# A change to a kernel

A Trainium2 kernel in Tile. Each change is traced through the code before it is run; then its result is given, and at the end why.

## The inputs

From the reference program:

~~~python
D_MODEL = 1024
BATCH = 1
SEQ = 256
DEPTH = 2
CHUNK = 64
D_MIX = D_MODEL
CONV_GROUPS = 8
CONV_GROUP_DIM = 64
W_CONV = CONV_GROUPS * CONV_GROUP_DIM
CONV_K = 3
LRU_HEADS = 8
LRU_HEAD_DIM = 64
W_LRU = LRU_HEADS * LRU_HEAD_DIM
LRU_CONV_K = 4
RG_C = 8.0
D_IN_TOT = 3 * W_CONV + 2 * W_LRU
D_FF = 3584
N_EXPERTS = 8
TOP_K = 2
N_DENSE = (DEPTH + 1) // 2
N_MOE = DEPTH // 2
EPS = 1e-6
kernel_name = "hybrid_shortconv_rglru_moe_trunk"
_drawn_inputs = setup_inputs
def setup_inputs(seed: int = 0) -> dict:
    key = jax.random.key(seed)
    ks = jax.random.split(key, 24)
    f32 = jnp.float32
    nrm = lambda k, shape, fan_in: jax.random.normal(k, shape, f32) * (fan_in ** -0.5)
    u = jax.random.uniform(ks[11], (DEPTH, W_LRU), f32, minval=0.9, maxval=0.999)
    a0 = u ** (1.0 / RG_C)
    lam = jnp.log(a0) - jnp.log1p(-a0)
    return {
        "x": jax.random.normal(ks[0], (BATCH, SEQ, D_MODEL), f32),
        "norm_mix": 1.0 + 0.02 * jax.random.normal(ks[1], (DEPTH, D_MODEL), f32),
        "norm_ffn": 1.0 + 0.02 * jax.random.normal(ks[2], (DEPTH, D_MODEL), f32),
        "norm_final": 1.0 + 0.02 * jax.random.normal(ks[3], (D_MODEL,), f32),
        "w_in": nrm(ks[4], (DEPTH, D_MODEL, D_IN_TOT), D_MODEL),
        "conv_w": nrm(ks[5], (DEPTH, CONV_K, W_CONV), CONV_K),
        "lru_conv_w": nrm(ks[6], (DEPTH, LRU_CONV_K, W_LRU), LRU_CONV_K),
        "lru_conv_b": 0.02 * jax.random.normal(ks[7], (DEPTH, W_LRU), f32),
        "lru_wa": nrm(ks[8], (DEPTH, LRU_HEADS, LRU_HEAD_DIM, LRU_HEAD_DIM), LRU_HEAD_DIM),
        "lru_ba": 0.02 * jax.random.normal(ks[9], (DEPTH, W_LRU), f32),
        "lru_wx": nrm(ks[10], (DEPTH, LRU_HEADS, LRU_HEAD_DIM, LRU_HEAD_DIM), LRU_HEAD_DIM),
        "lru_bx": 0.02 * jax.random.normal(ks[12], (DEPTH, W_LRU), f32),
        "lru_lambda": lam,
        "w_out": nrm(ks[13], (DEPTH, D_MIX, D_MODEL), D_MIX),
        "ffn_w_gate": nrm(ks[14], (N_DENSE, D_MODEL, D_FF), D_MODEL),
        "ffn_w_up": nrm(ks[15], (N_DENSE, D_MODEL, D_FF), D_MODEL),
        "ffn_w_down": nrm(ks[16], (N_DENSE, D_FF, D_MODEL), D_FF),
        "w_router": nrm(ks[17], (N_MOE, D_MODEL, N_EXPERTS), D_MODEL),
        "moe_w_gate": nrm(ks[18], (N_MOE, N_EXPERTS, D_MODEL, D_FF), D_MODEL),
        "moe_w_up": nrm(ks[19], (N_MOE, N_EXPERTS, D_MODEL, D_FF), D_MODEL),
        "moe_w_down": nrm(ks[20], (N_MOE, N_EXPERTS, D_FF, D_MODEL), D_FF),
    }
def setup_inputs(seed=0):
    import zlib
    import numpy as np
    out = dict(_drawn_inputs(seed))
    spreads = {}
    factors = {'norm_final': 8.996, 'lru_ba': 26.99, 'lru_bx': 8.0}
    for name, (base, spread) in spreads.items():
        noise = np.random.default_rng([zlib.crc32(name.encode()), seed]).standard_normal(out[name].shape)
        drawn = base * np.exp(spread * noise) if base else spread * noise
        out[name] = __import__('jax').numpy.asarray(drawn.astype(out[name].dtype))
    for name, factor in factors.items():
        out[name] = (out[name] * factor).astype(out[name].dtype)
    return out
~~~

## The kernel

This version passes the check below. Parts that the changes do not touch are left out, as marked.

~~~python
from contextlib import ExitStack
import concourse.bass as bass
import concourse.tile as tile
from concourse import mybir
from concourse._compat import with_exitstack
F32 = mybir.dt.float32
F16 = mybir.dt.float16
I32 = mybir.dt.int32
AF = mybir.ActivationFunctionType
OP = mybir.AluOpType
PSUM = bass.MemoryType.PSUM
P = 128
T = 256
D = 1024
KD = D // P
NE = 8
NG = 14
CAP = 80
EPS = 1e-6
SX = 16.0
SY = 4.0
SW = 256.0
IN_SCALE = 1.0 / (SX * SW)
OUT_SCALE = 1.0 / (SY * SW)
RAW = 11
PAIRS = 5
SPLIT = 9
MOE = 28 + 3 * NG
SPARE = (("gw", "ig"), ("a", "th"), ("cs", "r"))
LEAD = (7.0, 3.0)
FIRST_SPARE = MOE + 9 + RAW
TOGETHER = FIRST_SPARE + len(SPARE)
_SMALL = {}
_n = 0
for _name, _w in (("nm", 16), ("nf", 16), ("nl", 8), ("cw", 24), ("lw", 32), ("lb", 8), ("ba", 8),
                  ("bx", 8), ("lam", 8), ("wr", 64)):
    _SMALL[_name] = (_n, _n + _w)
    _n += _w
NSMALL = _n
NORMS = 40
@with_exitstack
def trunk(ctx: ExitStack, tc: tile.TileContext, x, w, we, small, gates, last, out):
    nc = tc.nc
    V, S, PE, G = nc.vector, nc.scalar, nc.tensor, nc.gpsimd
    const = ctx.enter_context(tc.tile_pool(name="const", bufs=1))
    rawp = ctx.enter_context(tc.tile_pool(name="rawp", bufs=PAIRS))
    spl = ctx.enter_context(tc.tile_pool(name="spl", bufs=SPLIT))
    wk = ctx.enter_context(tc.tile_pool(name="wk", bufs=1))
    pp = ctx.enter_context(tc.tile_pool(name="pp", bufs=4, space=PSUM))
    def t4(n, shape=(P, 4, T), dt=F32, **kw):
        return wk.tile(list(shape), dt, name=n, tag=n, **kw)
    def mm(shape=(P, 2, T), dt=F32):
        return pp.tile(list(shape), dt, name="mm", tag="mm", bufs=4)
    def acc(shape=(P, 2, T), dt=F32):
        return pp.tile(list(shape), dt, name="acc", tag="acc", bufs=4)
    xT = t4("xT", (P, KD, T))
    for k in range(0, KD, 2):
        nc.sync.dma_start(xT[:, k:k + 2], x[:, k:k + 2])
    sm = const.tile([P, NSMALL], F32, name="sm")
    nc.sync.dma_start(sm[:, :NORMS], small[:, :NORMS])
    par = {n: sm[:, a:b] for n, (a, b) in _SMALL.items()}
    raw, parts = {}, {}
    state = {"loaded": 0, "split": 0, "experts": False}
    NT = MOE + 3 * NG * NE
    def load(upto):
        while state["loaded"] < min(upto, NT, NT if state["experts"] else FIRST_SPARE):
            i = state["loaded"]
            at = i - FIRST_SPARE
            if 0 <= at < len(SPARE):
                raw[i] = [(slice(j * 1024, (j + 1) * 1024), t4(n, (P, 1024))) for j, n in enumerate(SPARE[at])]
            else:
                t = space(i)
                raw[i] = [(sl, t[:, sl]) for sl in pieces(i)]
            if i >= TOGETHER and i + 1 < NT - 2:
                raw[i + 1] = [(slice(0, 2048), space(i + 1))]
                nc.sync.dma_start(state["pair"], we[(i - MOE + 1) // 2].rearrange("p h c -> p (h c)"))
                state["loaded"] += 2
                continue
            for sl, t in raw[i]:
                nc.sync.dma_start(t, (w[i] if i < MOE else we[(i - MOE + 1) // 2][:, (i - MOE + 1) % 2])[:, sl])
            state["loaded"] += 1
    def space(i):
        if i == MOE + 18:
            return state["half"][:, :2048]
        if i == MOE + 19:
            return t4("extra", (P, 2048))
        k = (i + (i >= TOGETHER)) % 2
        if k == 0:
            state["pair"] = rawp.tile([P, 4096], F32, name="raw")
        if i == MOE + 4:
            state["half"] = state["pair"]
        return state["pair"][:, k * 2048:(k + 1) * 2048]
    def pieces(i):
        n = 2 if i in (0, NT - 2, NT - 1) else 1
        return [slice(j * 2048 // n, (j + 1) * 2048 // n) for j in range(n)]
    def split_pieces(r, t, step=2048):
        for sl, src in r:
            n = sl.stop - sl.start
            for k in range(0, n, step):
                to = slice(sl.start + k, sl.start + min(k + step, n))
                yield t[:, 0, to], t[:, 1, to], src[:, k:min(k + step, n)]
    def heads(r, t, step=2048):
        for hi, _, src in split_pieces(r, t, step):
            S.activation(hi, src, AF.Copy, scale=SW)
    def tails(r, t, step=2048):
        for hi, lo, src in split_pieces(r, t, step):
            V.scalar_tensor_tensor(lo, src, SW, hi, op0=OP.mult, op1=OP.subtract)
    def split_tile(i, r):
        t = spl.tile([P, 2, 2048], F16, name="hl")
        for piece in split_pieces(r, t):
            hi, lo, src = piece
            S.activation(hi, src, AF.Copy, scale=SW)
            V.scalar_tensor_tensor(lo, src, SW, hi, op0=OP.mult, op1=OP.subtract)
        parts[i] = [t[:, 0], t[:, 1]]
    def whole(i):
        return i >= MOE and ((i - MOE) % 6 == 5 or i == FIRST_SPARE)
    def split(upto):
        while state["split"] < min(upto, NT):
            i = state["split"]
            load(i + 1)
            if whole(i):
                parts[i] = [t[:, k:k + D] for _, t in raw.pop(i) for k in range(0, t.shape[1], D)]
            else:
                split_tile(i, raw.pop(i))
            state["split"] += 1
            load(i + 1 + RAW)
    def gate_weights(l):
        t = t4("gw", (P, 2, 4, P))
        nc.sync.dma_start(t, gates[:, l])
        return t
    load(3)
    nc.sync.dma_start(sm[:, NORMS:], small[:, NORMS:])
    load(4)
    gw = {0: gate_weights(0)}
    load(RAW)
    jp = const.tile([P, P], I32, name="jp")
    G.iota(jp, pattern=[[1, P]], base=0, channel_multiplier=-1)
    identf = const.tile([P, P], F32, name="identf")
    V.tensor_scalar(identf, jp, 0.0, None, op0=OP.is_equal)
    onesf = const.tile([P, 1], F32, name="onesf")
    V.memset(onesf, 1.0)
    early = const.tile([P, 1], F32, name="early")
    S.activation(early, onesf, AF.Sqrt)
    nsp = const.tile([P, 8], F32, name="nsp")
    psp = const.tile([P, 8], F32, name="psp")
    lws = const.tile([P, 32], F32, name="lws")
    wrg = const.tile([P, KD, NE], F32, name="wrg")
    def constants():
        lam = par["lam"]
        lt = const.tile([P, 6, 8], F32, name="lt")
# ... lines 151 to 169 left out
    def squares(ssq, sqs):
        V.tensor_tensor(sqs[0], sqs[0], sqs[1], op=OP.add)
        V.tensor_tensor(sqs[0][:, 0:2], sqs[0][:, 0:2], sqs[0][:, 2:4], op=OP.add)
        V.tensor_tensor(ssq, sqs[0][:, 0], sqs[0][:, 1], op=OP.add)
    def rows(sqs):
        ms = acc((P, 2))
        for n, sq in enumerate(sqs):
            for c in range(2):
                PE.matmul(ms[:, c:c + 1], sq[:, c * P:(c + 1) * P], onesf, start=(n == 0 and c == 0),
                          stop=(n == len(sqs) - 1), skip_group_check=True)
        sd = wk.tile([P, 2], F32, name="sd", bufs=2)
        r = wk.tile([P, 2], F32, name="rn", bufs=2)
        V.tensor_scalar(sd, ms, 1.0 / (D * SX * SX), EPS / (SX * SX), op0=OP.mult, op1=OP.add)
        S.activation(sd, sd, AF.Sqrt)
        V.reciprocal(r, sd)
        return r, sd
    def spread(cols, o):
        for c in range(2):
            PE.transpose(o[:, c * P:(c + 1) * P], cols[:, c:c + 1].to_broadcast([P, P]), identf)
    def limited(sd):
        sdl = wk.tile([P, 2], F32, name="sdl", bufs=2)
        rl = wk.tile([P, 2], F32, name="rl", bufs=2)
        V.tensor_scalar(sdl, sd, 1.0 / (8.0 * SX), None, op0=OP.max)
        V.reciprocal(rl, sdl)
        o = mm((P, T))
        spread(rl, o)
        rs = wk.tile([P, T], F32, name="rs", bufs=2)
        S.activation(rs, o, AF.Copy)
        nrm["rs"], nrm["sdl"] = rs, sdl
    def chunk(h, k, gcol, scale):
        xs = wk.tile([P, T], F32, name="xs", bufs=2)
        V.scalar_tensor_tensor(xs, xT[:, k], gcol[:, k:k + 1], scale, op0=OP.mult, op1=OP.mult)
        S.activation(h[:, 0, k], xs, AF.Copy)
        V.tensor_tensor(h[:, 1, k], xs, h[:, 0, k], op=OP.subtract)
    def first_norm(gcol):
        sqs = [t4("uc"), t4("ge")]
        for k in range(KD):
            S.activation(sqs[k // 4][:, k % 4], xT[:, k], AF.Square)
            if k % 2:
                V.tensor_tensor(sqs[k // 4][:, k % 4], sqs[k // 4][:, k % 4 - 1], sqs[k // 4][:, k % 4], op=OP.add)
# ... lines 210 to 217 left out
    def residual(accs, gcol):
# ... lines 219 to 225 left out
        def sums():
            ssq = wk.tile([P, T], F32, name="ssq")
            squares(ssq, sqs)
            r, sd = rows([ssq])
            q = wk.tile([P, 2], F32, name="q", bufs=2)
            V.scalar_tensor_tensor(q, r, IN_SCALE, nrm["sdl"], op0=OP.mult, op1=OP.mult)
            got["q"], got["sd"] = q, sd
        def finish():
            o = acc((P, T))
            spread(got["q"], o)
            nrm["rr"] = wk.tile([P, T], F32, name="rr", bufs=2)
            S.activation(nrm["rr"], o, AF.Copy)
            return got["sd"]
        return h, sums, finish
    def both(row):
        return row[:, None, :].to_broadcast([P, 2, T])
    def mm3(o, wt, cols, a_hi, a_lo, start, stop):
        PE.matmul(o, wt[0][:, cols], a_hi, start=start, stop=False, skip_group_check=True)
        PE.matmul(o, wt[0][:, cols], a_lo, start=False, stop=False, skip_group_check=True)
        PE.matmul(o, wt[1][:, cols], a_hi, start=False, stop=stop, skip_group_check=True)
    pos = {"t": 0}
    def take(n=1):
        i = pos["t"]
        pos["t"] += n
        return list(range(i, i + n))
    def proj(h, look):
        (i,) = take()
        split(i + 1)
        wt = parts.pop(i)
        o = mm()
        for k in range(KD):
            for c in range(2):
                mm3(o[:, c], wt, slice(k * 256 + c * P, k * 256 + (c + 1) * P), h[:, 0, k], h[:, 1, k],
                    start=(k == 0 and c == 0), stop=(k == KD - 1))
        split(i + 1 + look)
        return o
    def mixer(l, h, sums, finish, later):
# ... lines 263 to 296 left out
        if rr is not None:
            rr2 = wk.tile([P, T], F32, name="rr2")
            V.tensor_tensor(rr2, rr, rr, op=OP.mult)
        cs = t4("cs")
        def c_gate(s):
            o = proj(h, 2)
            sl = slice(2 * s, 2 * s + 2)
            if rr is not None:
                V.tensor_tensor(cs[:, sl], o, both(rr2), op=OP.mult)
            else:
                S.activation(cs[:, sl], o, AF.Copy, scale=IN_SCALE * IN_SCALE)
# ... lines 308 to 330 left out
        yb = wk.tile([P, 2, 4, T], F16, name="yb", tag="ge")
# ... lines 332 to 347 left out
        yc = wk.tile([P, 2, 4, T], F16, name="yc", tag="cs")
# ... lines 349 to 356 left out
        for n, kk in enumerate((4, 6, 0, 2)):
# ... lines 358 to 363 left out
            for q, d in order:
                y, k = (yb, kk + q - 4) if kk >= 4 else (yc, kk + q)
                mm3(accs[d // 2][:, d % 2], wt, slice(q * D + d * P, q * D + (d + 1) * P), y[:, 0, k], y[:, 1, k],
                    start=(n == 0 and q == 0 and d % 2 == 0), stop=(n == 3 and q == 1))
            split(i + 3)
        return accs
    def gate_up(ig, iu, h, n, between=None):
        if isinstance(iu, int) and iu < MOE:
            split(iu + 1)
        wts = [parts.pop(ig), parts.pop(iu)]
        if 4 * n <= 512:
            banks = [mm((P, 2, 2, n))]
            o = [[banks[0][:, a, c] for c in range(2)] for a in range(2)]
            first = {(0, 0)}
        else:
            banks = [mm((P, 2, n)) for _ in range(2)]
            o = [[banks[c][:, a] for c in range(2)] for a in range(2)]
            first = {(0, 0), (0, 1)}
        for a in range(2):
            for k in range(KD):
                for c in range(2):
                    mm3(o[a][c], wts[a], slice(k * 256 + c * P, k * 256 + (c + 1) * P), h(0, k), h(1, k),
                        start=(k == 0 and (a, c) in first), stop=(k == KD - 1))
            if a == 0 and between is not None:
                between()
        return banks
    def hidden(banks, n, hd, rr=None, tags=("ssq", "rr2")):
        for b, bank in enumerate(banks):
            if rr is not None:
                gu = wk.tile([P, 2, T], F32, name="gu", tag=("uc", "ge")[b])
                V.tensor_tensor(gu, bank, both(rr), op=OP.mult)
                bank, scale, sg, hf = gu, 1.0, gu[:, 0], gu[:, 1]
            else:
                shape = list(bank.shape[:1]) + list(bank.shape[2:])
                scale = IN_SCALE
                sg, hf = [wk.tile(shape, F32, name=f"sg{i}", tag=t) for i, t in enumerate(tags)]
            S.activation(sg, bank[:, 0], AF.Silu, scale=scale)
            if hd.dtype == F32:
                V.scalar_tensor_tensor(hd, bank[:, 1], scale * SY * SW, sg, op0=OP.mult, op1=OP.mult)
                continue
            V.scalar_tensor_tensor(hf, bank[:, 1], scale * SY, sg, op0=OP.mult, op1=OP.mult)
            sl = slice(0, 2) if len(banks) == 1 else b
            S.activation(hd[:, 0, sl], hf, AF.Copy)
            V.tensor_tensor(hd[:, 1, sl], hf, hd[:, 0, sl], op=OP.subtract)
        return hd
    def ffn(l, h, sums, finish, later):
        hh = lambda part, k: h[:, part, k]
        accs = []
        def down(g, i, hd):
            split(i + 1)
            wt = parts.pop(i)
            if g == 0:
                accs.extend(acc() for _ in range(4))
            order = [(c, d) for c in range(2) for d in range(KD)]
            if g == NG - 1:
                order = [(c, d) for d in range(KD) for c in range(2)]
            for c, d in order:
                mm3(accs[d // 2][:, d % 2], wt, slice(c * D + d * P, c * D + (d + 1) * P), hd[:, 0, c], hd[:, 1, c],
                    start=(g == 0 and c == 0 and d % 2 == 0), stop=(g == NG - 1 and c == 1))
        def space(g):
            return wk.tile([P, 2, 2, T], F16, name="hd", tag=("cs", "a", "th")[g % 3])
        waiting = []
        for g in range(NG):
            ig, iu, idn = take(3)
            banks = gate_up(ig, iu, hh, T, finish if g == 1 else None)
            split(idn + 1 + 3)
            if g == 0:
                sums()
                held = (banks, idn)
                continue
            if g == 1:
                waiting.append((0, held[1], hidden(held[0], T, space(0), nrm["rr"])))
                later()
            hd = hidden(banks, T, space(g), nrm["rr"])
            waiting.append((g, idn, hd))
            if 0 < g < NG - 1:
                down(*waiting.pop(0))
        while waiting:
            down(*waiting.pop(0))
        return accs
    def moe(l, accs, extra_load):
        base = pos["t"]
        state["experts"] = True
        split(MOE + 8)
        load(FIRST_SPARE + len(SPARE))
        gcol = par["nf"][:, l * 8:(l + 1) * 8]
        B = lambda n, *s, dt=F32: wk.tile([P, *s], dt, name=n)
        half = D // 2
        def yts(c, q):
            return xT[:, 4 * q + c:4 * q + c + 3:2]
        hg = wk.tile([P, 2, 2, D], F16, name="hg", tag="h")
        lg, slot, sel = B("lg", 2, NE), B("slot", 2, NE), B("sel", 2, NE, dt=F16)
        rS = B("rS", 2)
        def another(i, step):
            t = spl.tile([P, 2, 2048], F16, name="hl")
            parts[i] = [t[:, 0], t[:, 1]]
            return list(split_pieces(raw.pop(i), t, step))
        def head(piece):
            S.activation(piece[0], piece[2], AF.Copy, scale=SW)
        def tail(piece):
            V.scalar_tensor_tensor(piece[1], piece[2], SW, piece[0], op0=OP.mult, op1=OP.subtract)
        def routing():
            for piece in another(MOE + 8, 1024):
                head(piece)
                tail(piece)
            ninth = another(MOE + 9, 1024)
            logit = mm((P, 2, NE))
            ssq = wk.tile([P, T], F32, name="ssq")
            xg = [t4("uc"), t4("ge")]
            sqs = {}
            def residual_chunk(d):
                V.scalar_tensor_tensor(xT[:, d], accs[d // 2][:, d % 2], OUT_SCALE, xT[:, d], op0=OP.mult, op1=OP.add)
                for c in range(2):
                    PE.matmul(logit[:, c], xT[:, d, c * P:(c + 1) * P], wrg[:, d], start=(d == 0 and c == 0),
                              stop=(d == KD - 1), skip_group_check=True)
            def square(d):
                sqs[d] = ssq if d == 0 else wk.tile([P, T], F32, name="sq", tag=("xs", "rs", "rr")[d % 3], bufs=2)
                S.activation(sqs[d], xT[:, d], AF.Square)
            def weighted(a, b):
                for d in range(a, b):
                    S.activation(xg[d // 4][:, d % 4], xT[:, d], AF.Copy, scale=gcol[:, d:d + 1])
            def add(d):
                V.tensor_tensor(ssq, ssq, sqs[d], op=OP.add)
            for p in range(4):
                for d in (2 * p, 2 * p + 1):
                    residual_chunk(d)
                for d in (2 * p, 2 * p + 1):
                    square(d)
                for d in (2 * p - 2, 2 * p - 1):
                    if d > 0:
                        add(d)
                if p < 2:
                    weighted(2 * p, 2 * p + 2)
            weighted(4, 8)
            for d in (6, 7):
                add(d)
            above, same = B("above", 2, NE, NE), B("same", 2, NE, NE)
            rk, sd = B("rk", 2, NE), wk.tile([P, 2], F32, name="sd", bufs=2)
            ms = acc((P, 2))
            for c in range(2):
                PE.matmul(ms[:, c:c + 1], ssq[:, c * P:(c + 1) * P], onesf, start=(c == 0), stop=True,
                          skip_group_check=True)
            V.tensor_copy(lg, logit)
# ... lines 507 to 518 left out
            def turn(q, c):
                tr = turned[q, c] = (acc if (q, c) == (1, 1) else mm)((P, half))
                for z in range(4):
                    PE.transpose(tr[:, z * P:(z + 1) * P], xg[q][:, z, c * P:(c + 1) * P], identf)
                S.activation(hg[:, c, 0, q * half:(q + 1) * half], tr, AF.Copy, scale=rS[:, c:c + 1])
            def rest(q, c):
                sl = slice(q * half, (q + 1) * half)
                V.scalar_tensor_tensor(hg[:, c, 1, sl], turned[q, c], rS[:, c:c + 1], hg[:, c, 0, sl], op0=OP.mult,
                                       op1=OP.subtract)
# ... lines 528 to 538 left out
            for q in range(2):
                gather_products(0, q)
                gather_parts(0, q)
            for c in range(2):
                rest(1, c)
            for q in range(2, 4):
                gather_products(0, q)
                gather_parts(0, q)
            for piece in ninth:
                head(piece)
                tail(piece)
            S.activation(B("warm", 1), identf[:, 0:1], AF.Silu)
            load(MOE + 10 + RAW + len(SPARE))
        lists, got, hes = {}, {}, {}
        def gather_lists(e):
            lists[e] = wk.tile([P, 2, CAP], F16, name="oh", tag="rs", bufs=2)
            for c in range(2):
                V.tensor_scalar(lists[e][:, c], iota1, slot[:, c, e:e + 1], None, op0=OP.is_equal)
            hes[e] = wk.tile([P, KD, 2, CAP], F16, name="he", tag=("uc", "ge")[e % 2])
        def gather_products(e, q):
            o = got[e, q] = mm((P, 2, 2, CAP))
            for z in range(2):
                k = 2 * q + z
                for part in range(2):
                    for c in range(2):
                        PE.matmul(o[:, z, part], hg[:, c, part, k * P:(k + 1) * P], lists[e][:, c],
                                  start=(z == 0 and part == 0 and c == 0), stop=(c == 1), skip_group_check=True)
        def gather_parts(e, q):
            S.activation(hes[e][:, 2 * q:2 * q + 2], got.pop((e, q)), AF.Copy)
        comb = B("comb", 2, NE)
        def softmax():
            mx, ex, sv = B("mx", 2), B("ex", 2, NE), B("sv", 2)
            V.tensor_reduce(mx, lg, axis=mybir.AxisListType.X, op=OP.max)
            V.tensor_tensor(ex, lg, mx[:, :, None].to_broadcast([P, 2, NE]), op=OP.subtract)
            for c in range(2):
                V.tensor_scalar(ex[:, c], ex[:, c], rS[:, c:c + 1], 1.0 / SX, op0=OP.mult, op1=OP.mult)
            S.activation(ex, ex, AF.Exp)
            V.tensor_tensor(ex, ex, sel, op=OP.mult)
            V.tensor_reduce(sv, ex, axis=mybir.AxisListType.X, op=OP.add)
            V.reciprocal(sv, sv)
            V.tensor_scalar(sv, sv, 1.0 / SY, None, op0=OP.mult)
            V.tensor_tensor(comb, ex, sv[:, :, None].to_broadcast([P, 2, NE]), op=OP.mult)
        most, mx1, mxi, each = B("most", NE), B("mx1", 1), B("mxi", 1, dt=I32), B("each", NE, dt=I32)
        def lengths():
            total = mm((P, NE))
            for c in range(2):
                PE.matmul(total, onesq, sel[:, c], start=(c == 0), stop=(c == 1))
            V.tensor_copy(most, total)
            V.tensor_reduce(mx1, most, axis=mybir.AxisListType.X, op=OP.max)
            V.tensor_copy(mxi, mx1)
            V.tensor_copy(each, most)
        def turn_back(q):
            o = mm((P, 2, T))
            for c in range(2):
                for z in range(2):
                    PE.transpose(o[:, c, z * P:(z + 1) * P], xT[:, 2 * q + z, c * P:(c + 1) * P], identf)
            S.activation(xT[:, 2 * q:2 * q + 2], o, AF.Copy)
        sgt, back = {}, {}
        def scatter_turn(e):
            back[e] = mm((CAP, T))
            for c in range(2):
                PE.matmul(back[e][:, c * P:(c + 1) * P], lists[e][:, c], identh, start=(c == 0), stop=(c == 1),
                          skip_group_check=True)
        def scatter_copy(e):
            sgt[e] = wk.tile([CAP, T], F16, name="sgt", tag="rr", bufs=2)
            S.activation(sgt[e], back.pop(e), AF.Copy)
        steps = [(e, g) for e in range(NE) for g in range(NG)]
        eaccs = {}
        def down(e, g, i, hd):
            wt = parts.pop(i)
            if g == 0:
                eaccs[e] = [acc((CAP, half)) for _ in range(2)]
            if whole(i):
                for c in range(2):
                    for q in range(2):
                        PE.matmul(eaccs[e][q], hd[:, c], wt[c][:, q * half:(q + 1) * half], start=(g == 0 and c == 0),
                                  stop=(g == NG - 1 and c == 1), skip_group_check=True)
                return
            for c in range(2):
                for part, wpart in ((0, 0), (0, 1), (1, 0)):
                    for q in range(2):
                        PE.matmul(eaccs[e][q], hd[:, part, c], wt[wpart][:, c * D + q * half:c * D + (q + 1) * half],
                                  start=(g == 0 and c == 0 and part == 0 and wpart == 0),
                                  stop=(g == NG - 1 and c == 1 and part == 1), skip_group_check=True)
        def evacuate(e):
            ye = wk.tile([CAP, 2, D], F16, name="ye", tag="r")
            for q in range(2):
                sl = slice(q * half, (q + 1) * half)
                S.activation(ye[:, 0, sl], eaccs[e][q], AF.Copy, scale=OUT_SCALE * SY)
                V.scalar_tensor_tensor(ye[:, 1, sl], eaccs[e][q], OUT_SCALE * SY, ye[:, 0, sl], op0=OP.mult,
                                       op1=OP.subtract)
            return ye
        def combine(e, ye, c=None):
            for c in range(2) if c is None else (c,):
                for q in range(2):
                    o = mm((P, half))
                    for part in range(2):
                        PE.matmul(o, sgt[e][:, c * P:(c + 1) * P], ye[:, part, q * half:(q + 1) * half],
                                  start=(part == 0), stop=(part == 1))
                    V.scalar_tensor_tensor(yts(c, q), o.rearrange("p (n t) -> p n t", n=2), comb[:, c, e:e + 1],
                                           yts(c, q), op0=OP.mult, op1=OP.add)
        todo = {"heads": MOE + 10, "tails": MOE + 10, "n": 9}
        halves = {}
        def next_heads():
            while todo["heads"] < NT and whole(todo["heads"]):
                i = todo["heads"]
                parts[i] = [t[:, k:k + D] for _, t in raw.pop(i) for k in range(0, t.shape[1], D)]
                todo["heads"] += 1
            i = todo["heads"]
            if i == NT:
                return
            todo["heads"] += 1
            t = spl.tile([P, 2, 2048], F16, name="hl")
            halves[i] = (raw.pop(i), t)
            heads(*halves[i])
            parts[i] = [t[:, 0], t[:, 1]]
        def next_tails():
            while todo["tails"] < NT and whole(todo["tails"]):
                todo["tails"] += 1
            i = todo["tails"]
            if i == NT:
                return
            todo["tails"] += 1
            todo["n"] += 1
            tails(*halves.pop(i))
            load(i + 1 + RAW + len(SPARE))
        def groups():
            ready = None
            for n, (e, g) in enumerate(steps):
                ig, iu, idn = take(3)
                he = hes[e]
                bank = gate_up(ig, iu, lambda part, k: he[:, k, part], CAP)[0]
                if ready is not None and n > 1:
                    combine(*ready, c=(g - 1))
                    if g == 2:
                        ready = None
                if g == 4:
                    scatter_turn(e)
                if n == 10:
                    lengths()
                if e == 0 and 10 <= g < 14:
                    turn_back(g - 10)
                if 8 <= g < 12 and e + 1 < NE:
                    gather_products(e + 1, g - 8)
                if n:
                    down(*before)
                used = sum(not whole(i) for i in range(MOE, iu + 1))
                lead = LEAD[0] + (LEAD[1] - LEAD[0]) * n / (len(steps) - 1)
                k = max(1 if n == 0 else 0, used + int(lead) - todo["n"])
                sg, hf = [wk.tile([P, 2, CAP], F32, name=f"sg{j}", tag=t) for j, t in enumerate(("ssq", "rr2"))]
                hd = wk.tile([P, 2, CAP] if whole(idn) else [P, 2, 2, CAP], F32 if whole(idn) else F16, name="hdm",
                             tag="xs", bufs=2)
                for j in range(k + 2):
                    if j < k:
                        next_heads()
                    if j == 0:
                        S.activation(sg, bank[:, 0], AF.Silu, scale=IN_SCALE)
                    if j < k:
                        next_tails()
                    if j == 0:
                        V.scalar_tensor_tensor(hd if whole(idn) else hf, bank[:, 1],
                                               IN_SCALE * SY * (SW if whole(idn) else 1.0), sg, op0=OP.mult,
                                               op1=OP.mult)
                    if j == 1 and not whole(idn):
                        S.activation(hd[:, 0], hf, AF.Copy)
                        V.tensor_tensor(hd[:, 1], hf, hd[:, 0], op=OP.subtract)
                if n and before[1] == NG - 1:
                    ready = (before[0], evacuate(before[0]))
                if g == 4:
                    scatter_copy(e)
                if n == 12:
                    softmax()
                if g == 7 and e + 1 < NE:
                    gather_lists(e + 1)
                if 8 <= g < 12 and e + 1 < NE:
                    gather_parts(e + 1, g - 8)
                if n == 13:
                    counts["longest"] = nc.values_load(mxi[0:1, 0:1], min_val=0, max_val=T)
                if e == NE - 1 and g == 0:
                    extra_load()
                before = (e, g, idn, hd)
            return before
        counts = {}
# ... lines 722 to 725 left out
        with tc.If(longest > CAP):
# ... lines 727 to 729 left out
            h = spl.tile([P, 2, KD, T], F16, name="hall", tag="hl")
            for c in range(2):
                for k in range(KD):
                    o = mm((P, 2, P))
                    for part in range(2):
                        PE.matmul(o[:, part], hg[:, c, part, k * P:(k + 1) * P], identh, start=(part == 0),
                                  stop=(part == 1), skip_group_check=True)
                    S.activation(h[:, :, k, c * P:(c + 1) * P], o, AF.Copy)
            hh = lambda part, k: h[:, part, k]
            def all_tokens(e):
                banks = gate_up(("spill", 0), ("spill", 1), hh, T)
                hd = hidden(banks, T, wk.tile([P, 2, 2, T], F16, name="hds", tag="gw"), tags=("uc", "ge"))
                wt = parts.pop(("spill", 2))
                for c in range(2):
                    for q in range(2):
                        o = mm((P, half))
                        for z in range(2):
                            for n, (part, wpart) in enumerate(((0, 0), (0, 1), (1, 0))):
                                PE.matmul(o, hd[:, part, z, c * P:(c + 1) * P],
                                          wt[wpart][:, z * D + q * half:z * D + (q + 1) * half],
                                          start=(z == 0 and n == 0), stop=(z == 1 and n == 2))
                        V.scalar_tensor_tensor(yts(c, q), o.rearrange("p (n t) -> p n t", n=2), over[:, c, e:e + 1],
                                               yts(c, q), op0=OP.mult, op1=OP.add)
            for e in range(NE):
                count = nc.values_load(each[0:1, e:e + 1], min_val=0, max_val=T)
                with tc.If(count > CAP):
                    with tc.For_i(0, NG // 2, 1) as pair:
                        for n in range(6):
                            r = rawp.tile([P, 4096], F32, name="raw")
                            at = pair * 3 + (e * NG * 3 // 2 + (n + 1) // 2)
                            nc.sync.dma_start(r[:, :2048], we[bass.ds(at, 1), :, (n + 1) % 2].rearrange("o p c -> (o p) c"))
                            split_tile(("spill", n % 3), [(slice(0, 2048), r[:, :2048])])
                            if n % 3 == 2:
                                all_tokens(e)
        ready = B("ready", 1)
        S.activation(ready, xT[:, 0, 0:1], AF.Square)
        S.activation(ready, ready, AF.Sqrt)
        down(*before)
        combine(NE - 1, evacuate(NE - 1))
        return yts
    def routing_constants():
        V.tensor_scalar(upto, jp, 0.0, None, op0=OP.is_ge)
        V.memset(onesq, 1.0)
        V.tensor_scalar(identh, jp, 0.0, None, op0=OP.is_equal)
        G.iota(earlier, pattern=[[1, NE], [-1, NE]], base=0, channel_multiplier=0, allow_small_or_imprecise_dtypes=True)
        V.tensor_scalar(earlier, earlier, 0.0, None, op0=OP.is_gt)
        G.iota(iota1, pattern=[[1, CAP]], base=1, channel_multiplier=0, allow_small_or_imprecise_dtypes=True)
    upto = const.tile([P, P], F16, name="upto")
    onesq = const.tile([P, P], F16, name="onesq")
    identh = const.tile([P, P], F16, name="identh")
    earlier = const.tile([P, NE, NE], F32, name="earlier")
    iota1 = const.tile([P, CAP], F32, name="iota1")
    late = {}
    def gl_load():
        late["gl"] = t4("cs", (P, D))
        nc.sync.dma_start(late["gl"], last.partition_broadcast(P))
    nm, nf = par["nm"], par["nf"]
    h, sd = first_norm(nm[:, 0:8])
    V.tensor_scalar(lws, par["lw"], IN_SCALE, None, op0=OP.mult)
    def later0(sd):
        constants()
        limited(sd)
    accs = mixer(0, h, None, lambda: sd, later0)
    h, sums, finish = residual(accs, nf[:, 0:8])
    def later1():
        routing_constants()
        limited(nrm["sd1"])
    def finish1():
        nrm["sd1"] = finish()
    gw[1] = gate_weights(1)
# ... lines 800 to 803 left out
    gl = late["gl"]
    half = D // 2
    fs = wk.tile([P, 2, 2], F32, name="fs")
    fr = wk.tile([P, 2], F32, name="fr")
    for c in range(2):
        for q in range(2):
            junk = t4(("a", "th")[q], (P, half))
            S.activation(junk.rearrange("p (n t) -> p n t", n=2), yts(c, q), AF.Square, accum_out=fs[:, c, q:q + 1])
        V.tensor_tensor(fr[:, c:c + 1], fs[:, c, 0:1], fs[:, c, 1:2], op=OP.add)
        V.tensor_scalar(fr[:, c:c + 1], fr[:, c:c + 1], 1.0 / D, EPS, op0=OP.mult, op1=OP.add)
        S.activation(fr[:, c:c + 1], fr[:, c:c + 1], AF.Sqrt)
        V.reciprocal(fr[:, c:c + 1], fr[:, c:c + 1])
        ot = t4(("uc", "ge")[c], (P, D))
        for q in range(2):
            sl = slice(q * half, (q + 1) * half)
            V.tensor_tensor(ot[:, sl].rearrange("p (n t) -> p n t", n=2), yts(c, q),
                            gl[:, sl].rearrange("p (n t) -> p n t", n=2), op=OP.mult)
        for q in range(2):
            sl = slice(q * half, (q + 1) * half)
            if q == 0:
                S.activation(ot[:, sl], ot[:, sl], AF.Copy, scale=fr[:, c:c + 1])
            else:
                V.tensor_scalar(ot[:, sl], ot[:, sl], fr[:, c:c + 1], None, op0=OP.mult)
            nc.sync.dma_start(out[c * P:(c + 1) * P, sl], ot[:, sl])
def _stream(np, inputs):
    f = lambda n: np.ascontiguousarray(inputs[n], dtype=None)
    w_in, w_out = f("w_in"), f("w_out")
    tiles = []
    def mix(l):
        a = w_in[l].reshape(KD, P, 5, 2, 256)[:, :, [3, 4, 0, 2, 1]]
        tiles.append(a.transpose(2, 3, 1, 0, 4).reshape(10, P, 2048))
        b = w_out[l].reshape(4, 2, P, D)[[2, 3, 0, 1]]
        tiles.append(b.transpose(0, 2, 1, 3).reshape(4, P, 2048))
    def swiglu(to, wg, wu, wd):
        n = wg.shape[0]
        a = [m.reshape(n, KD, P, NG, 256).transpose(0, 3, 2, 1, 4).reshape(n, NG, 1, P, 2048) for m in (wg, wu)]
        a.append(wd.reshape(n, NG, 2, P, D).transpose(0, 1, 3, 2, 4).reshape(n, NG, 1, P, 2048))
        to.append(np.concatenate(a, axis=2).reshape(n * NG * 3, P, 2048))
    mix(0)
    swiglu(tiles, f("ffn_w_gate"), f("ffn_w_up"), f("ffn_w_down"))
# ... lines 844 to 848 left out
    return np.concatenate(tiles, axis=0), experts.reshape(-1, 2, P, 2048).transpose(0, 2, 1, 3)
# ... lines 850 to 864 left out
    w, we = _stream(np, inputs)
    return {"x": x, "w": w, "we": we, "small": small, "gates": gates, "last": a("norm_final")}
def kernel(**inputs):
# ... lines 868 to 872 left out
    for name, v in _layout(np, inputs).items():
        v = np.ascontiguousarray(v)
        arrays[f"in_{name}"] = v
        args.append(nc.dram_tensor(f"in_{name}", v.shape, mybir.dt.from_np(v.dtype), kind="ExternalInput").ap())
    args.append(nc.dram_tensor("out_0", (T, D), F32, kind="ExternalOutput").ap())
# ... lines 878 to 882 left out
~~~

## The check

Each version is built for the chip and then run in the instruction-level simulator with its race detector on. The run must end, and the outputs must be finite and agree with the reference within bounds. A version can fail by a data race, a semaphore race, a deadlock, NaN or inf, wrong values, a read of memory that it has not written, or a refusal by the build. The simulator fills memory that was never written with NaN and refuses most reads of bytes that still belong to an earlier tile. Tile gives a tile its slot at its first write; tiles of one tag take their slots in the order in which the code first writes them, while other ready work may be reordered; a deadlock over slots is found when the kernel is built.

## Change 1, to the kernel above

~~~diff
--- before.py
+++ after.py
@@ -29,7 +29,7 @@
 SPARE = (("gw", "ig"), ("a", "th"), ("cs", "r"))
 LEAD = (7.0, 3.0)
 FIRST_SPARE = MOE + 9 + RAW
-TOGETHER = FIRST_SPARE + len(SPARE)
+TOGETHER = MOE + 59
 _SMALL = {}
 _n = 0
 for _name, _w in (("nm", 16), ("nf", 16), ("nl", 8), ("cw", 24), ("lw", 32), ("lb", 8), ("ba", 8),
@@ -43,7 +43,6 @@
     nc = tc.nc
     V, S, PE, G = nc.vector, nc.scalar, nc.tensor, nc.gpsimd
     const = ctx.enter_context(tc.tile_pool(name="const", bufs=1))
-    rawp = ctx.enter_context(tc.tile_pool(name="rawp", bufs=PAIRS))
     spl = ctx.enter_context(tc.tile_pool(name="spl", bufs=SPLIT))
     wk = ctx.enter_context(tc.tile_pool(name="wk", bufs=1))
     pp = ctx.enter_context(tc.tile_pool(name="pp", bufs=4, space=PSUM))
@@ -62,34 +61,53 @@
     raw, parts = {}, {}
     state = {"loaded": 0, "split": 0, "experts": False}
     NT = MOE + 3 * NG * NE
+    spaces = [(wk.tile([P, 4096], F32, name=f"raw{j}"), h) for j in range(PAIRS) for h in range(2)]
+    spaces.append((wk.tile([P, 2048], F32, name="raw"), 0))
+    taken = {}
+    def space(i):
+        mate = taken.get(i - 1)
+        better = [s for s in spaces if mate and s[0] is mate[0]] if (i - MOE) % 2 == 0 else             [(t, h) for t, h in spaces if (t, 1 - h) in spaces]
+        t, h = taken[i] = (better or spaces)[0]
+        spaces.remove((t, h))
+        return t[:, h * 2048:(h + 1) * 2048]
+    def pairs():
+        return [t for t, h in spaces if h == 0 and (t, 1) in spaces]
+    def release(i):
+        if i in taken:
+            spaces.append(taken.pop(i))
+    def load_spare():
+        for at, names in enumerate(SPARE):
+            i = FIRST_SPARE + at
+            raw[i] = [(slice(j * 1024, (j + 1) * 1024), t4(n, (P, 1024))) for j, n in enumerate(names)]
+            for sl, t in raw[i]:
+                nc.sync.dma_start(t, source(i)[:, sl])
+    def source(i):
+        return w[i] if i < MOE else we[(i - MOE + 1) // 2][:, (i - MOE + 1) % 2]
     def load(upto):
         while state["loaded"] < min(upto, NT, NT if state["experts"] else FIRST_SPARE):
             i = state["loaded"]
-            at = i - FIRST_SPARE
-            if 0 <= at < len(SPARE):
-                raw[i] = [(slice(j * 1024, (j + 1) * 1024), t4(n, (P, 1024))) for j, n in enumerate(SPARE[at])]
+            if i == FIRST_SPARE:
+                state["loaded"] += len(SPARE)
+                continue
+            if i >= TOGETHER and (i - MOE) % 2 and i + 1 < NT - 2 and (pairs() or len(raw) > 3):
+                if not pairs():
+                    return
+                t = pairs()[0]
+                for h in range(2):
+                    taken[i + h] = (t, h)
+                    spaces.remove((t, h))
+                    raw[i + h] = [(slice(0, 2048), t[:, h * 2048:(h + 1) * 2048])]
+                nc.sync.dma_start(t, we[(i - MOE + 1) // 2].rearrange("p h c -> p (h c)"))
+                state["loaded"] += 2
+                continue
+            elif not spaces:
+                return
             else:
                 t = space(i)
                 raw[i] = [(sl, t[:, sl]) for sl in pieces(i)]
-            if i >= TOGETHER and i + 1 < NT - 2:
-                raw[i + 1] = [(slice(0, 2048), space(i + 1))]
-                nc.sync.dma_start(state["pair"], we[(i - MOE + 1) // 2].rearrange("p h c -> p (h c)"))
-                state["loaded"] += 2
-                continue
             for sl, t in raw[i]:
-                nc.sync.dma_start(t, (w[i] if i < MOE else we[(i - MOE + 1) // 2][:, (i - MOE + 1) % 2])[:, sl])
+                nc.sync.dma_start(t, source(i)[:, sl])
             state["loaded"] += 1
-    def space(i):
-        if i == MOE + 18:
-            return state["half"][:, :2048]
-        if i == MOE + 19:
-            return t4("extra", (P, 2048))
-        k = (i + (i >= TOGETHER)) % 2
-        if k == 0:
-            state["pair"] = rawp.tile([P, 4096], F32, name="raw")
-        if i == MOE + 4:
-            state["half"] = state["pair"]
-        return state["pair"][:, k * 2048:(k + 1) * 2048]
     def pieces(i):
         n = 2 if i in (0, NT - 2, NT - 1) else 1
         return [slice(j * 2048 // n, (j + 1) * 2048 // n) for j in range(n)]
@@ -122,6 +140,7 @@
                 parts[i] = [t[:, k:k + D] for _, t in raw.pop(i) for k in range(0, t.shape[1], D)]
             else:
                 split_tile(i, raw.pop(i))
+                release(i)
             state["split"] += 1
             load(i + 1 + RAW)
     def gate_weights(l):
@@ -442,10 +461,10 @@
             down(*waiting.pop(0))
         return accs
     def moe(l, accs, extra_load):
-        base = pos["t"]
         state["experts"] = True
         split(MOE + 8)
-        load(FIRST_SPARE + len(SPARE))
+        load(NT)
+        load_spare()
         gcol = par["nf"][:, l * 8:(l + 1) * 8]
         B = lambda n, *s, dt=F32: wk.tile([P, *s], dt, name=n)
         half = D // 2
@@ -466,6 +485,7 @@
             for piece in another(MOE + 8, 1024):
                 head(piece)
                 tail(piece)
+            release(MOE + 8)
             ninth = another(MOE + 9, 1024)
             logit = mm((P, 2, NE))
             ssq = wk.tile([P, T], F32, name="ssq")
@@ -481,7 +501,7 @@
                 S.activation(sqs[d], xT[:, d], AF.Square)
             def weighted(a, b):
                 for d in range(a, b):
-                    S.activation(xg[d // 4][:, d % 4], xT[:, d], AF.Copy, scale=gcol[:, d:d + 1])
+                    G.tensor_scalar(xg[d // 4][:, d % 4], xT[:, d], gcol[:, d:d + 1], None, op0=OP.mult)
             def add(d):
                 V.tensor_tensor(ssq, ssq, sqs[d], op=OP.add)
             for p in range(4):
@@ -492,9 +512,9 @@
                 for d in (2 * p - 2, 2 * p - 1):
                     if d > 0:
                         add(d)
-                if p < 2:
-                    weighted(2 * p, 2 * p + 2)
-            weighted(4, 8)
+                weighted(2 * p, 2 * p + 2)
+                if p > 1:
+                    head(ninth[p - 2])
             for d in (6, 7):
                 add(d)
             above, same = B("above", 2, NE, NE), B("same", 2, NE, NE)
@@ -545,10 +565,10 @@
                 gather_products(0, q)
                 gather_parts(0, q)
             for piece in ninth:
-                head(piece)
                 tail(piece)
+            release(MOE + 9)
             S.activation(B("warm", 1), identf[:, 0:1], AF.Silu)
-            load(MOE + 10 + RAW + len(SPARE))
+            load(NT)
         lists, got, hes = {}, {}, {}
         def gather_lists(e):
             lists[e] = wk.tile([P, 2, CAP], F16, name="oh", tag="rs", bufs=2)
@@ -605,6 +625,11 @@
         steps = [(e, g) for e in range(NE) for g in range(NG)]
         eaccs = {}
         def down(e, g, i, hd):
+            products(e, g, i, hd)
+            if whole(i):
+                release(i)
+                load(NT)
+        def products(e, g, i, hd):
             wt = parts.pop(i)
             if g == 0:
                 eaccs[e] = [acc((CAP, half)) for _ in range(2)]
@@ -661,7 +686,8 @@
             todo["tails"] += 1
             todo["n"] += 1
             tails(*halves.pop(i))
-            load(i + 1 + RAW + len(SPARE))
+            release(i)
+            load(NT)
         def groups():
             ready = None
             for n, (e, g) in enumerate(steps):
@@ -688,17 +714,28 @@
                 sg, hf = [wk.tile([P, 2, CAP], F32, name=f"sg{j}", tag=t) for j, t in enumerate(("ssq", "rr2"))]
                 hd = wk.tile([P, 2, CAP] if whole(idn) else [P, 2, 2, CAP], F32 if whole(idn) else F16, name="hdm",
                              tag="xs", bufs=2)
+                if n == 0:
+                    tenth = another(todo["heads"], 1024)
+                    for piece in tenth:
+                        head(piece)
                 for j in range(k + 2):
-                    if j < k:
+                    if j < k and n:
                         next_heads()
                     if j == 0:
                         S.activation(sg, bank[:, 0], AF.Silu, scale=IN_SCALE)
-                    if j < k:
+                    if j < k and n:
                         next_tails()
+                    elif j < k:
+                        tail(tenth[0])
                     if j == 0:
                         V.scalar_tensor_tensor(hd if whole(idn) else hf, bank[:, 1],
                                                IN_SCALE * SY * (SW if whole(idn) else 1.0), sg, op0=OP.mult,
                                                op1=OP.mult)
+                    if j == 0 and n == 0:
+                        tail(tenth[1])
+                        release(todo["tails"])
+                        todo.update(heads=todo["heads"] + 1, tails=todo["tails"] + 1, n=todo["n"] + 1)
+                        load(NT)
                     if j == 1 and not whole(idn):
                         S.activation(hd[:, 0], hf, AF.Copy)
                         V.tensor_tensor(hd[:, 1], hf, hd[:, 0], op=OP.subtract)
@@ -750,15 +787,16 @@
                                           start=(z == 0 and n == 0), stop=(z == 1 and n == 2))
                         V.scalar_tensor_tensor(yts(c, q), o.rearrange("p (n t) -> p n t", n=2), over[:, c, e:e + 1],
                                                yts(c, q), op0=OP.mult, op1=OP.add)
+            spill = [t[:, h * 2048:(h + 1) * 2048] for t, h in spaces[:3]]
             for e in range(NE):
                 count = nc.values_load(each[0:1, e:e + 1], min_val=0, max_val=T)
                 with tc.If(count > CAP):
                     with tc.For_i(0, NG // 2, 1) as pair:
                         for n in range(6):
-                            r = rawp.tile([P, 4096], F32, name="raw")
+                            r = spill[n % 3]
                             at = pair * 3 + (e * NG * 3 // 2 + (n + 1) // 2)
-                            nc.sync.dma_start(r[:, :2048], we[bass.ds(at, 1), :, (n + 1) % 2].rearrange("o p c -> (o p) c"))
-                            split_tile(("spill", n % 3), [(slice(0, 2048), r[:, :2048])])
+                            nc.sync.dma_start(r, we[bass.ds(at, 1), :, (n + 1) % 2].rearrange("o p c -> (o p) c"))
+                            split_tile(("spill", n % 3), [(slice(0, 2048), r)])
                             if n % 3 == 2:
                                 all_tokens(e)
         ready = B("ready", 1)
~~~

### Trace

1. The hunks, in order.
 - `TOGETHER` goes from 93 (70+9+11+3) to `MOE + 59` = 129.
 - Pool `rawp` (5 slots of 16 KiB) goes.
 - A list `spaces` of `wk` tiles `raw0`..`raw4` with halves h, plus a `raw` tile of 8 KiB, with `taken`, `space`, `pairs`, `release`, `load_spare` and `source`. `load` takes from that list and may return early; the old `space` with `half` and `extra` goes.
 - `split` releases a tile after `split_tile`.
 - `moe`: `load(NT)` and `load_spare()`; `release(MOE + 8)`; `weighted` moves to GpSimd; heads of `ninth` move earlier; `release(MOE + 9)`.
 - `down` wraps `products`, then releases whole tiles. `next_tails` releases. For n == 0 the tenth tile is split in two pieces.
 - The spill path uses `spaces[:3]`.

2. Space. Old: `rawp` 5 × 16 KiB = 80 KiB plus `extra` 8 KiB = 88 KiB per partition. New: tags `raw0`..`raw4` at 16 KiB and `raw` at 8 KiB, bufs=1, again 88 KiB. The total does not grow.

3. The construction of the list. The line is `spaces = [(wk.tile([P, 4096], F32, name=f"raw{j}"), h) for j in range(PAIRS) for h in range(2)]`. The element expression is evaluated for every (j, h). For j=0, h=0 it calls `wk.tile` and gives tile A0; for j=0, h=1 it calls `wk.tile` again and gives another tile, B0. So ten 4096-wide tiles are made, two per name, not five shared by two halves.
 The tag follows the name: `groups` asks for tag `ssq` and shares that slot with `wk.tile(..., name="ssq")` elsewhere. So A0 and B0 have one tag, `raw0`, and pool `wk` has `bufs=1`. They have one slot between them, in which A0 must be released before B0 gets it.

4. Which tile of weights lands in which of them? i=0: `(0 - 70) % 2 == 0`, `taken.get(-1)` is None, `better` is empty, so `spaces[0]` = (A0, 0). It is written by two DMAs, as `pieces(0)` gives two halves. i=1: odd, so `better` asks for `(t, 1 - h) in spaces`; if tiles compare by identity, no pair has both halves and `better` is empty, so `spaces[0]` = (B0, 1). B0 is first written in [2048:4096], by the DMA of weight tile 1. If they compare otherwise, `better` could differ in choice, but every B tile is still a separate allocation that has to be first written for 11 tiles to be held.
 On the identity reading i=2..9 take A1, B1, ..., A4, B4, and i=10 takes `raw`. After `load(RAW)` all eleven entries are in use.

5. Is A0 finished before B0's first write can be needed? `split(1)`, called by the first `proj`, runs `split_tile(0, ...)`, then `release(0)`, which only appends (A0, 0) to the Python list; it tells Tile nothing. Then `load(12)` reaches i=11, where `space(11)` returns the only entry, (A0, 0). So A0 is written again by the DMA of tile 11, read again by `split_tile(11, ...)`, appended again, and so on. One A0 object keeps accessors through the dense feed-forward part. Tile's release of A0 depends on all its accessors, so the slot stays with A0 until the last of them.

6. Does that close a cycle? The DMA of tile 1 writes B0 and needs A0's release. A0's release needs at least the split of tile 11 (`S.activation(hi, src, ...)` into a new `hl` tile). Tag `hl` has `SPLIT` = 9 slots, and its tiles are first written in code order: tile 0 first, tile 1 second, tile 11 twelfth. The split of tile 1 reads B0, so its `hl` tile cannot be first written before B0 is loaded; tile 11's `hl` tile comes after it in that order. So tile 11's split waits on tile 1's load, and tile 1's load waits on A0's release, which waits on tile 11's split. Nothing on the page breaks this loop. Besides, the ninth-slot limit alone makes tile 11 wait for the release of an earlier `hl` tile, which the projection matmuls must read first.
 The same holds for `raw1` to `raw4`. The weights are not reachable by another path: `proj` pops `parts` for i=1 on every run.

7. Could tracing stop earlier, with a Python error? In the dense part `split(i)` releases i before `load(i + 1 + RAW)`, so one entry is free at each trip. At the last trips of `split(MOE + 8)`, tile 75 is whole (5 % 6 == 5) and keeps its entry; `load` then returns on `not spaces`. `load_spare` fills `raw[90..92]`, and the loop skips those at `i == FIRST_SPARE`. At i ≥ 129, `pairs()` is empty on the identity reading, so odd tiles wait until `len(raw)` ≤ 3 and then load singly; `raw` still refills, since `load(NT)` follows each tail and each whole product. Tracing looks able to reach the scheduler.

8. The remaining places.
 - `G.tensor_scalar` reads `xT` and `gcol` and writes `xg`, all SBUF; the Trainium skill bars GpSimd from PSUM.
 - `head(ninth[p - 2])` for p=2,3 touches `ninth[0]` and `ninth[1]`: with step 1024 a 2048-wide tile gives two pieces, and the heads precede `tail(piece)`.
 - For n=0, `another(todo["heads"], 1024)` pops tile 80 (10 % 6 = 4, not whole), with `used` = 2, `lead` = 7 and `todo["n"]` = 9. So k = max(1, 0) = 1, and both tails run at j=0.
 - `wk` spill entries are read in order through the DMA's own writes. Lines of `routing` are partly left out and nothing here rests on them.

9. Weighing. The double allocation per name gives a slot cycle on every schedule, met when slots are assigned, before any value is computed. It needs no timing coincidence, and slot cycles are found at build, which is a deadlock and not a space refusal, since the bytes fit. The remaining doubt is whether a pool call with a repeated name could hand back the same tile; nothing printed says so, and repeated names such as `rs` and `sd` get fresh tiles elsewhere. The forecast is a deadlock over the `raw0`..`raw4` slots.

Verdict before the run: it deadlocks (chance of passing: 5 in 100).

### Result

The version deadlocked.

~~~text
DeadlockException: Deadlock detected!
Tile raw0_75 (needed by I-87, InstDMACopy from kernel.py::109) is waiting for a slot of tag 'raw0' (without tag= or offset=, a tile's tag is its name) of pool 'wk' (bufs=1); all of that tag's slots are held by raw0_74.
Tile raw1_77 (needed by I-90, InstDMACopy from kernel.py::109) is waiting for a slot of tag 'raw1' (without tag= or offset=, a tile's tag is its name) of pool 'wk' (bufs=1); all of that tag's slots are held by raw1_76.
Tile raw2_79 (needed by I-94, InstDMACopy from kernel.py::109) is waiting for a slot of tag 'raw2' (without tag= or offset=, a tile's tag is its name) of pool 'wk' (bufs=1); all of that tag's slots are held by raw2_78.
Tile raw3_81 (needed by I-96, InstDMACopy from kernel.py::109) is waiting for a slot of tag 'raw3' (without tag= or offset=, a tile's tag is its name) of pool 'wk' (bufs=1); all of that tag's slots are held by raw3_80.
Tile raw4_83 (needed by I-98, InstDMACopy from kernel.py::109) is waiting for a slot of tag 'raw4' (without tag= or offset=, a tile's tag is its name) of pool 'wk' (bufs=1); all of that tag's slots are held by raw4_82.
Tile gw_1110 (needed by I-1111, InstDMACopy from kernel.py::148) is waiting for a slot of tag 'gw' (without tag= or offset=, a tile's tag is its name) of pool 'wk' (bufs=1); all of that tag's slots are held by gw_91.
If the tiles on a line above must be live at the same time, raise bufs= for their tag or give some of them another tag.
  line 916, in kernel: with tile.TileContext(nc) as tc:
~~~

## Trying a fix

Steps 3 to 6 found this: `raw0_74` is the tile made for h=0 and `raw0_75` the one for h=1, likewise up to `raw4_82` and `raw4_83`. A repair must create one tile per name and let both halves refer to it.

~~~diff
--- before.py
+++ after.py
@@ -62,5 +62,6 @@
     state = {"loaded": 0, "split": 0, "experts": False}
     NT = MOE + 3 * NG * NE
-    spaces = [(wk.tile([P, 4096], F32, name=f"raw{j}"), h) for j in range(PAIRS) for h in range(2)]
+    wide = [wk.tile([P, 4096], F32, name=f"raw{j}") for j in range(PAIRS)]
+    spaces = [(t, h) for t in wide for h in range(2)]
     spaces.append((wk.tile([P, 2048], F32, name="raw"), 0))
     taken = {}
~~~

Five wide tiles now hold their five slots alone, and later loads of a half wait for earlier accesses to its bytes, not for a slot. The total stays 88 KiB. `pairs()` can now find two free halves, so the combined load and the early return at `TOGETHER` run for the first time. Whole tiles hold about three of eleven halves, which should leave enough loaded tiles for `next_heads`. A missing `raw` entry or an unforeseen wait in that part is the remaining risk. Chance of passing: 86 in 100.

The patched version passed the check.

The run confirms the cause: with one tile per name the build ends and the check passes, though the patched version was not run on a chip. The patch cures the fault, adds no order of its own and keeps the change. The forecast says the "early return" runs "for the first time". By the printed lines, an empty `pairs()` with more than three `raw` entries took it in the failing version's trace too. "eleven halves" are ten halves and the 8 KiB `raw` tile. The estimate of "about three" was not measured.

## Why change 1 failed

The rule is that tiles of one tag share its `bufs` slots and that a tile gives its slot up only after all its accesses; the message itself adds that a tile without `tag=` or `offset=` takes its name as its tag. Appending to `spaces` is Python bookkeeping and frees no slot. Before the change `space` called `rawp.tile` only when `k == 0`, kept the result in `state["pair"]` for the other half, and had `PAIRS` slots for that one tag.

On a chip. The build stops while the instructions are being ordered, so no program exists and nothing reaches a chip.

The trace in hindsight. Step 3 decided it, and steps 4 to 6 carried it to the slot cycle. Step 9 asked whether a repeated name could hand back the same tile; the two ids per tag show that it does not. Step 7's "Tracing looks able to reach the scheduler" held. The `gw` line was not foreseen and is likely a consequence, since it went away with the same one-line repair. Step 8 named no second fault, and the patched version keeps those lines.

To carry over. When a pool is replaced by a hand-kept list of tiles, count how often the `tile()` call is evaluated in the comprehension and compare the tiles per tag, which is the name where no `tag=` or `offset=` is given, with `bufs`; then check whether a Python free list keeps an old tile in use while another of its tag waits.
